# A change to a kernel

A Trainium2 kernel in Tile for eight cores. Each change is traced through the code before it is run; then its result is given, and at the end why.

## The inputs

From the reference program:

~~~python
D_MODEL = 1024
BATCH = 1
SEQ = 512
DEPTH = 1
DEC_BATCH = 1
DEC_SEQ = 1024
PAST_LEN = 128
D_CONV = D_MODEL // 2
D_HYENA = D_MODEL // 2
CONV_KERNEL = 31
SHORT_KERNEL = 3
HYENA_ORDER = 2
N_BANDS = 16
FILTER_EMB = 1 + 2 * N_BANDS
FILTER_HIDDEN = 64
N_DIRS = 2
D_FF = 4 * D_MODEL
N_MOD = 6
LN_EPS = 1e-5
DECAY_TARGET = 1e-2
FAST_DECAY_PCT = 0.3
SLOW_DECAY_PCT = 1.5
MAX_DECAY = math.log(DECAY_TARGET) / FAST_DECAY_PCT
MIN_DECAY = math.log(DECAY_TARGET) / SLOW_DECAY_PCT
IN_WIDTH = 2 * D_CONV + (HYENA_ORDER + 1) * D_HYENA + 2 * D_MODEL
DEEPNORM_ALPHA = (2.0 * DEPTH) ** 0.25
DEEPNORM_BETA = (8.0 * DEPTH) ** -0.25
kernel_name = "conditioned_conformer_hyena_hybrid_encoder"
_first_inputs = setup_float32
_narrow_inputs = setup_float32
~~~

The reference program's inputs, by name, type and shape, before any split over the cores:

~~~text
x_prompt: bfloat16 [1, 512, 1024]
x_sample: bfloat16 [1, 1024, 1024]
c_prompt: bfloat16 [1, 1024]
c_sample: bfloat16 [1, 1024]
w_ada: bfloat16 [1, 1024, 6144]
b_ada: bfloat16 [1, 6144]
w_in: bfloat16 [1, 1024, 4608]
conv_dw_w: bfloat16 [1, 31, 512]
conv_dw_b: bfloat16 [1, 512]
conv_ln_g: bfloat16 [1, 512]
conv_ln_b: bfloat16 [1, 512]
conv_pw_w: bfloat16 [1, 512, 1024]
hy_short_w: bfloat16 [1, 3, 1536]
hy_short_b: bfloat16 [1, 1536]
hy_ffn_w1: bfloat16 [1, 33, 64]
hy_ffn_b1: bfloat16 [1, 64]
hy_sin_freq: bfloat16 [1, 64]
hy_ffn_w2: bfloat16 [1, 64, 64]
hy_ffn_b2: bfloat16 [1, 64]
hy_ffn_w3: bfloat16 [1, 64, 2048]
hy_skip: bfloat16 [1, 2, 512]
hy_out_w: bfloat16 [1, 512, 1024]
w_out: bfloat16 [1, 1024, 1024]
ln1_g: bfloat16 [1, 1024]
ln1_b: bfloat16 [1, 1024]
mlp_w1: bfloat16 [1, 1024, 4096]
mlp_b1: bfloat16 [1, 4096]
mlp_w2: bfloat16 [1, 4096, 1024]
mlp_b2: bfloat16 [1, 1024]
ln2_g: bfloat16 [1, 1024]
ln2_b: bfloat16 [1, 1024]
~~~

## The kernel

This version passes the check below. Parts that the changes do not touch are left out, as marked.

~~~python
import math
import ml_dtypes
import numpy as np
import concourse.bass as bass
import concourse.tile as tile
from concourse import mybir
BF = mybir.dt.bfloat16
F32 = mybir.dt.float32
I32 = mybir.dt.int32
ALU = mybir.AluOpType
ACT = mybir.ActivationFunctionType
NCORE = 8
GROUPS = [list(range(NCORE))]
ALPHA = 2.0 ** 0.25
# ... lines 15 to 52 stand in the diff
CLEAR = 2.0 ** 60
ALPHA_HI = 1.1875
TWO_PI_HI = 6.28125
TWO_PI_LO = 2 * math.pi - 6.28125
def input_shard_spec():
# ... lines 58 to 69 left out
def _consts():
# ... lines 71 to 91 left out
    parts = []
# ... lines 93 to 97 left out
    mx, mn = math.log(1e-2) / 0.3, math.log(1e-2) / 1.5
    deltas = np.abs(np.linspace(mn, mx, 512))
    dec = np.zeros((8, 128, 12, 2, 64))
# ... lines 101 to 113 left out
    idx = np.zeros((8, 128, 8), np.int32)
# ... lines 115 to 137 left out
    misc = np.zeros((8, 128, 640), f)
    misc[:, :, 0:128] = np.eye(128)
    for r in range(8):
        st = -1 if r >= 4 else 1
# ... lines 142 to 146 left out
    pair = np.zeros((128, 128), f)
    pair[np.arange(128), np.arange(128)] = 0.5
    pair[np.arange(128), (np.arange(128) + 64) % 128] = 0.5
    out["pair"] = pair
    sel = np.zeros((16, 8, 128))
# ... lines 152 to 157 left out
def kernel(tc, ins, outs):
    nc = tc.nc
    V, S, G, PE, SY = nc.vector, nc.scalar, nc.gpsimd, nc.tensor, nc.sync
# ... lines 161 to 168 left out
        tc.manual_schedule(engines={mybir.EngineType.Pool, mybir.EngineType.SP}),
    ):
        def T(shape, dt, name, t0=0, t1=999):
            return cp.tile(list(shape), dt, name=name, tag=name, offset=PLACE[name])
# ... lines 173 to 181 left out
        PA, PB, PC = mkps(ppa, "psa"), mkps(ppb, "psb"), mkps(ppc, "psc")
# ... lines 183 to 186 left out
        idx = T([128, 12], I32, "idx")
        SY.dma_start(out=idx[:], in_=K["idx"][bass.ds(pid, 1)].rearrange("o p k -> (o p) k"))
        crow = T([16, 128], BF, "crow", 0, 8)
        SY.dma_start(out=crow[0:8], in_=ins["c_sample"][0].rearrange("(k d) -> k d", d=128))
        SY.dma_start(out=crow[8:16], in_=ins["c_prompt"][0].rearrange("(k d) -> k d", d=128))
        misc = T([128, 640], BF, "misc")
        S.dma_start(out=misc[:], in_=K["misc"][bass.ds(pida, 1)].rearrange("o p k -> (o p) k"))
# ... lines 194 to 196 left out
        wada1 = T([128, 8, 256], BF, "wada1", 0, 12)
        SY.dma_start(out=wada1[:], in_=wsrc[:, :, bass.ds(pid * 256, 256)])
        warm = T([1, 2], F32, "warm", 0, 8)
# ... lines 200 to 212 left out
        one2 = T([1, 2], BF, "one2", 0, 50)
        V.memset(one2[:], 1.0)
        hall = T([128, 8, 96], BF, "hall")
        rcvS = T([128, 8, 192], BF, "rcvS")
        rcvP = T([64, 8, 192], BF, "rcvP")
        mall1 = T([16, 256], BF, "mall1")
        cm = tc.collective(replica_groups=GROUPS, shared_outs=[mall1[:]], sems=1)
# ... lines 220 to 223 left out
        R2 = T([124, 128], BF, "R2", 0, 20)
        shr = T([36, 128], BF, "shr", 0, 20)
        gather(shr[:], ins["hy_short_w"][0].rearrange("t (b c) -> (t b) c", c=128), 6, 36)
        gather(R2[:], ins["conv_dw_w"][0].rearrange("t (b c) -> (t b) c", c=128), 5, 124)
        w1r = T([33, 64], BF, "w1r", 0, 20)
        S.dma_start(out=w1r[:], in_=ins["hy_ffn_w1"][0])
# ... lines 230 to 235 left out
        wf = T([4, 33, 64], BF, "wf", 0, 20)
        S.dma_start(out=wf[0:3].rearrange("a k c -> a (k c)"),
                    in_=ins["hy_ffn_w1"][0].rearrange("k c -> (k c)").partition_broadcast(3))
        brow1 = T([1, 256], BF, "brow1", 0, 12)
        S.dma_start(out=brow1[:], in_=ins["b_ada"][0, bass.ds(pida * 256, 256)].unsqueeze(0))
        queue = []
        wt = {}
        def wq(name, shape, *loads):
            queue.append((name, shape, loads))
        def issue(n=1):
            for _ in range(n):
                if queue:
                    name, shape, loads = queue.pop(0)
                    t = wp.tile(shape, BF, name="w_" + name, tag="w")
                    for dst, src in loads:
                        SY.dma_start(out=dst(t), in_=src)
                    wt[name] = t
        def cols(src, c0, n=2):
# ... lines 254 to 277 left out
        R1 = T([47, 128], BF, "R1", 0, 20)
# ... lines 279 to 282 left out
        SY.dma_start(out=R1[0:32], in_=r128("mlp_b1"))
        SY.dma_start(out=R1[32:36], in_=r128("conv_dw_b"))
        SY.dma_start(out=R1[36:40], in_=r128("conv_ln_g"))
        SY.dma_start(out=R1[40:44], in_=r128("conv_ln_b"))
        w2b = T([128, 64], BF, "w2b", 0, 30)
        w3s = T([128, 4, 64], BF, "w3s", 0, 45)
# ... lines 289 to 292 left out
        sbias = T([1, 1536], BF, "sbias", 0, 32)
        SY.dma_start(out=sbias[:], in_=ins["hy_short_b"][:, :])
        one128 = T([1, 128], BF, "one128", 0, 32)
# ... lines 296 to 298 left out
        sc = T([128, 16], BF, "sc", 0, 40)
        S.activation(sc[:], pc[:, 0:16], ACT.Silu)
        def modrows(tag, w, brow, n, t0, t1):
            pm = PC("pm" + tag)
            for k in range(8):
                PE.matmul(pm[0:2, 0:n], lhsT=sc[:, k::8], rhs=w[:, k, :], start=(k == 0), stop=False)
            PE.matmul(pm[0:2, 0:n], lhsT=one2[:], rhs=brow[:], start=False, stop=True)
            row = T([2, n], BF, "mrow" + tag, t0, t1)
            S.activation(row[:], pm[0:2, 0:n], ACT.Copy)
            return row
        def modsend(tag, row, n):
            out = T([16, n], BF, "mall" + tag)
            with tc.collective(replica_groups=GROUPS, shared_outs=[out[:]], sems=1) as cc:
                inc = cc.remote_dma_broadcast_einops(out[:], row[:], remote_sem=cc.sems[0], repeat="R s c -> S (R s) c")
                cc.wait_inc(cc.sems[0], inc, acquire=[out[:]])
            return out
        def modcols(tag, rows, n):
            p = PB("pmt" + tag)
            for j in range(n):
                PE.matmul(p[:, 16 * j:16 * j + 16], lhsT=rows[:, 128 * j:128 * j + 128], rhs=ident[0:16, 0:16], start=True, stop=True)
            c = T([128, n, 8, 2], F32, "mc" + tag)
            V.tensor_copy(c[:].rearrange("p a b c -> p (a b c)"), p[:, 0:16 * n])
            c1 = T([128, n, 8, 2], F32, "mcp" + tag)
# ... lines 322 to 338 stand in the diff
            mv = stats_of([x[:, 0:512], x[:, 512:1024]], n, name, 0)
            rs = rstd_of(mv[0:n, 1:2], n, name, 0)
            xn = xw[:, 2 + i]
            V.tensor_scalar(xn[0:n], x[0:n], mv[0:n, 0:1], rs[0:n], ALU.subtract, ALU.mult)
            return xn
        def xtrans(xn):
            pT = [PA(f"x{i}_p", BF) for i in range(2)]
            for i, n in enumerate((128, 124)):
                for k in range(8):
                    c0 = 252 * (k % 4) + 128 * i
                    PE.transpose(pT[k // 4][:, c0:c0 + n], xn[i][0:n, 128 * k:128 * k + 128], ident[0:n, 0:n])
            return pT
        w1h = T([33, 64], F32, "w1h", 0, 12)
        V.tensor_scalar(w1h[:], w1r[:], GRID, GRID, ALU.add, ALU.subtract)
        w1hb = T([33, 64], BF, "w1hb", 0, 20)
        V.tensor_copy(w1hb[:], w1h[:])
        w1l = T([33, 64], BF, "w1l", 0, 20)
        V.tensor_tensor(w1l[:], w1r[:], w1h[:], ALU.subtract)
        S.dma_start(out=wf[3:4].rearrange("a k c -> a (k c)"), in_=w1l[:])
        fb = T([128, 96, 100], F32, "fb", 0, 30)
        V.memset(fb[:, :, 0:1], CLEAR)
        V.memset(fb[:, :, 1:2], -CLEAR)
        def dots(k0):
            m = min(33, k0 + 5) - k0
            pa, pb = PC(f"fs{k0}"), PB(f"fd{k0}")
            for k in range(k0, k0 + m):
                cs = slice(96 * (k - k0), 96 * (k - k0) + 96)
                for g in range(2):
                    PE.matmul(pa[64 * g:64 * g + 64, cs], lhsT=w1hb[0:k + 1], rhs=zh[0:k + 1, g, :], start=True, stop=True)
                for g in range(2):
# ... lines 369 to 378 stand in the diff
        def layer(layer, hl):
            hsrc = fb[:, :, 98]
            if layer:
                p = PC("fl2")
                PE.matmul(p[:, 0:96], lhsT=w2f[:], rhs=hl[:], start=True, stop=True)
                hsrc = p[:, 0:96]
            arg = T([128, 96], F32, f"arg{layer}", 0, 36)
            V.tensor_scalar(arg[:], hsrc, c1[:, 44 + layer:45 + layer], c1[:, 46:47], ALU.add, ALU.mult)
            tmp = T([128, 96], F32, f"tmp{layer}", 0, 36)
            V.tensor_scalar(tmp[:], arg[:], 1.0 / (2 * math.pi), MAGIC, ALU.mult, ALU.add)
            V.tensor_scalar(tmp[:], tmp[:], MAGIC, None, ALU.subtract)
            V.scalar_tensor_tensor(arg[:], tmp[:], -TWO_PI_HI, arg[:], ALU.mult, ALU.add)
            V.scalar_tensor_tensor(arg[:], tmp[:], -TWO_PI_LO, arg[:], ALU.mult, ALU.add)
# ... lines 392 to 398 left out
        mrow1 = modrows("1", wada1, brow1, 256, 0, 14)
        inc = cc1.remote_dma_broadcast_einops(mall1[:], mrow1[:], remote_sem=cc1.sems[0], repeat="R s c -> S (R s) c")
        cc1.wait_inc(cc1.sems[0], inc, acquire=[mall1[:]])
        cm.__exit__(None, None, None)
        cm2 = tc.collective(replica_groups=GROUPS, shared_outs=[hall[:], rcvS[:], rcvP[:]], sems=3)
        cc2 = cm2.__enter__()
        dots(0)
        pT = xtrans(xn)
        dots(5)
        dots(10)
        hold2 = T([1, 32], BF, "hold2", 0, 14)
        SY.dma_start(out=hold2[:], in_=mall1[0:1, 0:32])
        issue(5)
        dec = T([128, 12, 1, 128], BF, "dec", 0, 45)
        SY.dma_start(out=dec[:].rearrange("p a b c -> p (a b c)"),
                     in_=K["dec"][bass.ds(pid, 1)].rearrange("o p k -> (o p) k"))
        skipb = T([128, 2, 64], BF, "skipb", 0, 55)
        SY.dma_start(out=skipb[:], in_=ins["hy_skip"][0][:, bass.ds(pid * 64, 64)].partition_broadcast(128))
        cfs = wp.tile([128, 4, 1024], BF, name="cfs", tag="w")
        SY.dma_start(out=cfs[:], in_=K["cf_s"][:, :, :])
        issue(3)
        cfip = wp.tile([128, 3072], BF, name="cfip", tag="w")
        cfp = cfip[0:64, 0:2048].rearrange("p (r k) -> p r k", r=4)
        cip = cfip[:, 2048:3072].rearrange("p (b t) -> p b t", b=4)
        SY.dma_start(out=cfp, in_=K["cf_p"][:, :, :])
        SY.dma_start(out=cip, in_=K["ci_p"][:, :, :])
        sel = T([16, 8, 128], BF, "sel", 0, 110)
        SY.dma_start(out=sel[:], in_=K["sel"][:, :, :])
# ... lines 427 to 446 stand in the diff
        PE.transpose(pr[:, 256:292], shr[:], ident[0:36, 0:36])
        shc = T([128, 36], F32, "shc", 0, 30)
        V.tensor_copy(shc[:], pr[:, 256:292])
        c1 = T([128, 48], F32, "c1")
        V.tensor_copy(c1[:, 0:47], pr[:, 0:47])
        dwc = T([128, 124], F32, "dwc", 0, 65)
        V.tensor_scalar(dwc[:], pr[:, 128:252], 0.5, None, ALU.mult)
        dsh = T([128, 3, 12, 128], BF, "dsh", 4, 32)
        def short_taps(g, eng):
            for b in range(4 * g, 4 * g + 4):
                for s in range(3):
                    col = shc[:, 12 * s + b:12 * s + b + 1]
                    if eng is V:
                        V.tensor_scalar(dsh[:, s, b, :], ident, col, None, ALU.mult)
                    else:
                        S.activation(dsh[:, s, b, :], ident, ACT.Copy, scale=col)
        hyT = T([128, 12, 224], BF, "hyT", 12, 32)
        sndS = T([128, 8, 3, 64], BF, "sndS", 12, 36)
        sndP = T([64, 8, 3, 64], BF, "sndP", 12, 36)
        ddw = [None] * 4
        def build_taps(b, j0, j1):
            if j0 == 0:
                ddw[b] = dp.tile([128, 31, 128], BF, name=f"ddw{b}", tag="dd")
            for j in range(j0, j1):
                S.activation(ddw[b][:, j, :], ident, ACT.Copy, scale=dwc[:, 4 * j + b:4 * j + b + 1])
# ... lines 472 to 478 stand in the diff
            bg = sbias[:, 512 * g:512 * g + 512]
            for b in range(4):
                PE.matmul(pS[:, 128 * b:128 * b + 128], lhsT=one128[:], rhs=bg[:, 128 * b:128 * b + 128], start=True, stop=False)
                for s in range(3):
                    PE.matmul(pS[:, 128 * b:128 * b + 128], lhsT=hyT[:, 4 * g + b, s:s + 128], rhs=dsh[:, s, 4 * g + b, :],
                              start=False, stop=(s == 2))
            for b in range(4):
                PE.matmul(pP[0:64, 128 * b:128 * b + 128], lhsT=one128[:, 0:64], rhs=bg[:, 128 * b:128 * b + 128], start=True, stop=False)
                for s in range(3):
                    PE.matmul(pP[0:64, 128 * b:128 * b + 128], lhsT=hyT[:, 4 * g + b, 158 + s:222 + s],
                              rhs=dsh[:, s, 4 * g + b, :], start=False, stop=(s == 2))
            for p, snd, n in ((pS, sndS, 128), (pP, sndP, 64)):
                S.activation(snd[:, :, g, :], p[0:n].rearrange("p (a c) -> p a c", c=64), ACT.Copy)
# ... lines 492 to 511 left out
        w2f = T([128, 128], F32, "w2f", 0, 32)
        V.memset(w2f[:], 0.0)
        for h in range(2):
            V.tensor_copy(w2f[64 * h:64 * h + 64, 64 * h:64 * h + 64], w2b[64 * h:64 * h + 64])
# ... lines 516 to 518 left out
        i0 = cc2.remote_dma_broadcast_einops(hall[:], hl[:], remote_sem=cc2.sems[0], repeat="R p c -> S p R c")
        i1 = cc2.remote_dma_broadcast_einops(rcvS[:], sndS[:].rearrange("p a g c -> p a (g c)"), remote_sem=cc2.sems[1],
                                            rearrange="R p S c -> S p R c")
        i2 = cc2.remote_dma_broadcast_einops(rcvP[:], sndP[:].rearrange("p a g c -> p a (g c)"), remote_sem=cc2.sems[2],
                                            rearrange="R p S c -> S p R c")
        cc2.wait_inc(cc2.sems[0], i0, acquire=[hall[:]])
        cc2.wait_inc(cc2.sems[1], i1, acquire=[rcvS[:]])
# ... lines 526 to 532 stand in the diff
        brow2 = T([1, 512], BF, "brow2", 0, 40)
        SY.dma_start(out=brow2[:], in_=ins["b_ada"][0, bass.ds(pid * 512 + 2048, 512)].unsqueeze(0))
        cis = wp.tile([128, 8, 512], BF, name="cis", tag="w")
# ... lines 536 to 549 stand in the diff
        tga = T([128, 16, 192], BF, "tga", 36, 90)
        def gate(i, u):
            w = wt[f"g{i}"]
            p = PB(f"g{i}{u}")
            for v in range(2):
                for k in range(8):
                    PE.matmul(p[:, 192 * v:192 * v + 192], lhsT=w[:, k, 128 * (2 * u + v):128 * (2 * u + v) + 128],
                              rhs=hM[:, k, :], start=(k == 0), stop=(k == 7))
            S.activation(tga[:, 4 * i + 2 * u:4 * i + 2 * u + 2].rearrange("p a c -> p (a c)"), p[:, 0:384],
                         ACT.Tanh, scale=0.5)
            if u:
                issue(1)
        a1 = T([128, 4, 192], BF, "a1", 45, 76)
        da = T([128, 2, 222], F32, "da", 45, 70)
        def dtaps(j0, j1):
            for j in range(j0, j1):
                for b in (2, 3):
                    wj = dwc[:, 4 * j + b:4 * j + b + 1]
                    acc = da[:, b - 2, :]
                    if j == 0:
                        V.tensor_scalar(acc, pd[:, b, 0:222], wj, c1[:, 32 + b:33 + b], ALU.mult, ALU.add)
                    elif j < 30:
                        V.scalar_tensor_tensor(acc, pd[:, b, j:j + 222], wj, acc, ALU.mult, ALU.add)
                    else:
                        for d0, c0, n in ((0, 0, 128), (128, 158, 64)):
                            V.scalar_tensor_tensor(a1[:, b, d0:d0 + n], pd[:, b, j + c0:j + c0 + n], wj, da[:, b - 2, c0:c0 + n],
                                                   ALU.mult, ALU.add)
# ... lines 577 to 582 left out
        ones = T([128, 128], BF, "ones", 0, 90)
        V.memset(ones[:], 1.0 / 512)
        onesf = T([128, 128], F32, "onesf", 0, 90)
# ... lines 586 to 634 left out
        hd = T([128, 12, 2, 128], BF, "hd", 32, 50)
# ... lines 636 to 643 left out
        sd = T([128, 2, 24, 64], BF, "sd", 36, 55)
# ... lines 645 to 650 left out
        def spectra(tag, nb, fsm, mm, hook):
            F = T([128, 4, nb, 2, 64], BF, "F" + tag, 36, 57)
            nj = nb
            for b in range(nb):
                hook(b)
                p = PC(f"F{tag}{b}")
                for kind in range(4):
                    for j in range(nj):
                        PE.matmul(p[:, 128 * kind:128 * kind + 128], lhsT=fsm(kind, j, b),
                                  rhs=mm(kind, j), start=(j == 0), stop=(j == nj - 1))
                V.scalar_tensor_tensor(F[:, 0, b].rearrange("p o c -> p (o c)"), skipb[:].rearrange("p o c -> p (o c)"),
                                       1.0 / (256 * nb), p[:, 0:128], ALU.mult, ALU.add)
                S.activation(F[:, 1:4, b].rearrange("p q o c -> p q (o c)"),
                             p[:, 128:512].rearrange("p (q c) -> p q c", q=3), ACT.Copy)
            return F
        def combine(tag, nb, F):
            H1 = T([128, 2, 2 * nb, 2, 64], BF, "H1" + tag, 36, 76)
            H2 = T([128, 2, 2 * nb, 2, 64], BF, "H2" + tag, 36, 76)
            lo, hi = slice(0, nb), slice(nb, 2 * nb)
            for o in range(2):
                Ce, Co, Se, So = (F[:, q, :, o, :] for q in range(4))
                for dst1, dst2, a, b_, op in (
                    (H1[:, o, lo, 0], H2[:, o, hi, 1], Ce, Co, ALU.add),
                    (H1[:, o, hi, 0], H2[:, o, lo, 1], Ce, Co, ALU.subtract),
                    (H2[:, o, lo, 0], H1[:, o, hi, 1], So, Se, ALU.add),
                    (H2[:, o, hi, 0], H1[:, o, lo, 1], So, Se, ALU.subtract),
                ):
                    V.tensor_tensor(dst1, a, b_, op)
                    S.activation(dst2, dst1, ACT.Copy)
            return H1, H2
        def mm_of(base, nj):
            def f(kind, j):
                blk = (kind % 2) * 6 + base + j
# ... lines 684 to 700 stand in the diff
        HP = combine("p", 2, FP)
        uP = lc_u("p", 0, eP, 64, 2, cfp)
        avb(1)
        issue(2)
        mall2 = modsend("2", modrows("2", wada2, brow2, 512, 0, 50), 512)
        issue(4)
# ... lines 707 to 715 stand in the diff
        lc_q("s", 0, yS, rcvS[:, :, 64:128], z0[0][:], 128, 4, cis)
        eS = lc_e("s", z0[0][:], 128)
# ... lines 718 to 724 stand in the diff
        issue(1)
        gate(1, 0)
        build_taps(1, 10, 20)
# ... lines 728 to 734 stand in the diff
        cc3 = cm3.__enter__()
        i0 = cc3.remote_dma_broadcast_einops(rz[0][:], z1[0][:], remote_sem=cc3.sems[0], rearrange="R p S c -> S p R c")
        lc_q("p", 1, yP, rcvP[:, :, 128:192], z1[1][:], 64, 2, cip)
        i1 = cc3.remote_dma_broadcast_einops(rz[1][:], z1[1][:], remote_sem=cc3.sems[1], rearrange="R p S c -> S p R c")
        cc3.wait_inc(cc3.sems[0], i0, acquire=[rz[0][:]])
        cc3.wait_inc(cc3.sems[1], i1, acquire=[rz[1][:]])
        cm3.__exit__(None, None, None)
        issue(2)
# ... lines 743 to 750 stand in the diff
        xc = T([128, 4, 192], BF, "xc", 50, 80)
        V.tensor_tensor(xc[:], a1[:], bc(pmn[:, 0:192].unsqueeze(1), [128, 4, 192]), ALU.subtract)
        sq = T([128, 4, 192], BF, "sq", 50, 80)
        V.tensor_tensor(sq[:], xc[:], xc[:], ALU.mult)
        pvr = PB("pvr")
        for i, (c0, n) in enumerate(((0, 128), (128, 64))):
            for b in range(4):
                PE.matmul(pvr[0:n, i:i + 1], lhsT=sq[:, b, c0:c0 + n], rhs=ones[:, 0:1], start=(b == 0), stop=(b == 3))
        vr = T([128, 2], F32, "vr", 30, 80)
        V.memset(vr[:], 1.0)
        V.tensor_scalar(vr[:, 0:1], pvr[:, 0:1], EPS, None, ALU.add)
        V.tensor_scalar(vr[0:64, 1:2], pvr[0:64, 1:2], EPS, None, ALU.add)
        rs5 = T([128, 2], F32, "rs5", 30, 80)
        G.tensor_tensor(rs5[:], vr[:], bc(mhalf, [128, 2]), ALU.pow)
        dg = T([128, 192], F32, "dg", 50, 80)
# ... lines 766 to 771 stand in the diff
        xn5 = T([128, 4, 192], BF, "xn5", 50, 80)
        V.tensor_tensor(xn5[:], xc[:], bc(prs[:, 0:192].unsqueeze(1), [128, 4, 192]), ALU.mult)
        aT = T([128, 4, 192], BF, "aT", 55, 85)
        for b in range(4):
            S.activation(aT[:, b, :], xn5[:, b, :], ACT.Silu, bias=c1[:, 40 + b:41 + b], scale=c1[:, 36 + b:37 + b])
        order.__exit__(None, None, None)
        mA = T([128, 8, 192], BF, "mA", 55, 95)
        mT = T([128, 8, 192], BF, "mT", 80, 100)
        for i in range(4):
            p = PB(f"ya{i}")
            for v in range(2):
                d = 2 * i + v
                for k in range(4):
                    PE.matmul(p[:, 192 * v:192 * v + 192], lhsT=wt["pw"][:, k, 128 * d:128 * d + 128], rhs=aT[:, k, :],
                              start=(k == 0), stop=(k == 3))
# ... lines 787 to 806 stand in the diff
            V.tensor_tensor(t[:], row["G2", s][:], row["mlp_b2", s][:], ALU.mult)
            gb2.append(t)
        zT = T([128, 4, 192], BF, "zT", 80, 95)
        for i, (n, c0) in enumerate(((128, 0), (64, 128))):
            p = PA(f"zt{n}", BF)
# ... lines 812 to 814 left out
            V.tensor_copy(zT[:, :, c0:c0 + n], p[:, 0:512].rearrange("p (b c) -> p b c", c=128)[:, :, 0:n])
        for c0, n, per in ((128, 64, 8), (0, 128, 4)):
            for d0 in range(0, 8, per):
                p = PA(f"yb{c0}{d0}")
                for v in range(per):
                    d = d0 + v
                    for k in range(4):
                        PE.matmul(p[:, n * v:n * v + n], lhsT=wt["ho"][:, k, 128 * d:128 * d + 128], rhs=zT[:, k, c0:c0 + n],
                                  start=(k == 0), stop=(k == 3))
                mb = T([128, per, n], BF, f"mb{c0}{d0}", 80, 95)
                V.scalar_tensor_tensor(mb[:], tga[:, 8 + d0:8 + d0 + per, c0:c0 + n], 1.0,
                                       p[:].rearrange("p (a c) -> p a c", c=n), ALU.add, ALU.mult)
                V.tensor_tensor(mT[:, d0:d0 + per, c0:c0 + n], mb[:], mA[:, d0:d0 + per, c0:c0 + n], ALU.add)
        issue(1)
        def norm_stats(z, s, name, t):
            if s == 0:
                mv = stats_of(z, 128, name, t)
                mu, rs = mv[:, 0:1], rstd_of(mv[:, 1:2], 128, name, t)
# ... lines 833 to 854 stand in the diff
        pre = [None, None]
        for s in (1, 0):
            W = 1024 if s == 0 else 512
            t0 = 94 - 8 * s
            if s == 0:
                parts = []
                for m in range(2):
                    p = PA(f"wo{m}")
                    for k in range(8):
                        PE.matmul(p[:], lhsT=mT[:, k, 0:128], rhs=wt[f"wo{m}"][:, k, :], start=(k == 0), stop=(k == 7))
                    parts.append(p)
            else:
                p = PB("woP")
                for k in range(8):
                    for m in range(2):
                        PE.matmul(p[64 * m:64 * m + 64, :], lhsT=mT[:, k, 128:192], rhs=wt[f"wo{m}"][:, k, :], start=(k == 0), stop=(k == 7))
                parts = [p]
            za = T([128, W], F32, f"za{s}", t0, t0 + 14)
            for m, p in enumerate(parts):
                cs = slice(512 * m, 512 * m + 512)
# ... lines 875 to 886 stand in the diff
            for k in range(W // 128):
                PE.transpose(p[:, 128 * k:128 * k + 128], hn[:, 128 * k:128 * k + 128], perm[s])
                for k2, src, c0, n in ([(k, 128 * k, 0, 128)] if s == 0 else
                                       [(k + 4 * a, 128 * k + 64 * a, 128, 64) for a in range(2)]):
                    if k2 % 2:
                        V.tensor_scalar(h2[:, k2, c0:c0 + n], p[:, src:src + n], sl(k2), sh(k2), ALU.mult, ALU.add)
                    else:
                        S.activation(h2[:, k2, c0:c0 + n], p[:, src:src + n], ACT.Identity, bias=sh(k2), scale=sl(k2))
            V.scalar_tensor_tensor(x1[:], x1[:], ALPHA, gb2[s][:], ALU.mult, ALU.add)
            xq = T([128, W], BF, f"xq{s}", t0)
            for m in range(W // 512):
                px = PC(f"xq{s}{m}")
                cs = slice(512 * m, 512 * m + 512)
                PE.matmul(px[:], lhsT=perm[s], rhs=x1[:, cs], start=True, stop=True)
                S.activation(xq[:, cs], px[:], ACT.Copy)
            pre[s] = xq
        f = T([128, 32, 192], BF, "fT", 98, 150)
        pools = [PA, PB]
        cnt = [0]
        def mlp1(js, c0, n):
# ... lines 907 to 925 left out
        issue(4)
        every = (T([128, 8, 1024], BF, "everyS", 100, 170), T([128, 8, 512], BF, "everyP", 100, 170))
        for s in range(2):
            W = 1024 if s == 0 else 512
            zf = T([128, W], F32, f"z2{s}", 126 + 10 * s, 160)
            if s == 0:
                pz = [PA(f"m2S{m}") for m in range(2)]
                for js, ms in ((range(24), (0, 1)), (range(24, 32), (0,)), (range(24, 32), (1,))):
                    for j in js:
                        for m in ms:
                            PE.matmul(pz[m][:], lhsT=f[:, j, 0:128], rhs=wt[f"m2_{j // 4}"][:, j % 4, 512 * m:512 * m + 512],
                                      start=(j == 0), stop=(j == 31))
                for m in range(2):
                    cs = slice(512 * m, 512 * m + 512)
                    V.tensor_tensor(zf[:, cs], pz[m][:], row["G2", s][:, cs], ALU.mult)
                    V.tensor_tensor(zf[:, cs], zf[:, cs], pre[s][:, cs], ALU.add)
            else:
                pz = PB("m2P")
                for j in range(32):
                    for m in range(2):
                        PE.matmul(pz[64 * m:64 * m + 64, :], lhsT=f[:, j, 128:192], rhs=wt[f"m2_{j // 4}"][:, j % 4, 512 * m:512 * m + 512],
                                  start=(j == 0), stop=(j == 31))
# ... lines 948 to 956 stand in the diff
                cc4 = cm4.__enter__()
            inc = cc4.remote_dma_broadcast_einops(ev, o[:], remote_sem=cc4.sems[s], repeat="R p c -> S p R c")
            cc4.wait_inc(cc4.sems[s], inc, acquire=[ev])
            if s == 1:
                cm4.__exit__(None, None, None)
            if s == 0:
                dst = outs[1][0].rearrange("(r p) c -> p r c", p=128)
                SY.dma_start(out=dst[:, 0:4, :], in_=ev[:, 0:4, :])
                S.dma_start(out=dst[:, 4:8, :], in_=ev[:, 4:8, :])
            else:
                dst = outs[0][0].rearrange("(r p) c -> p r c", p=64)
                for a, eng in ((0, SY), (1, S)):
                    eng.dma_start(out=dst[:, :, 512 * a:512 * a + 512], in_=ev[64 * a:64 * a + 64])
~~~

## The check

Each version is built for the chip and then run in the instruction-level simulator with its race detector on. The run must end, and the outputs must be finite and agree with the reference within bounds. A version can fail by a data race, a semaphore race, a deadlock, NaN or inf, wrong values, a read of memory that it has not written, or a refusal by the build. The simulator fills memory that was never written with NaN and refuses most reads of bytes that still belong to an earlier tile. Tile gives a tile its slot at its first write; tiles of one tag take their slots in the order in which the code first writes them, while other ready work may be reordered; a deadlock over slots is found when the kernel is built.

## Change 1, to the kernel above

~~~diff
--- before.py
+++ after.py
@@ -15,38 +15,38 @@
 EPS = 1e-5
 WBUFS = 13
 PLACE = {
-    "fb": 0, "fT": 0, "tga": 0, "rcvS": 38400, "hT": 41472, "dsh": 45568,
-    "sel": 54784, "hM": 6144, "r_ln2_b": 12288, "everyS": 14336, "misc": 56832, "rcvP": 58112,
-    "r_ln2_g": 30720, "hyT": 61184, "r_ln1_b": 14336, "h2T": 32768, "a1": 9216, "rp_ln2_g": 35840,
-    "r_ln1_g": 16384, "everyP": 36864, "H1s": 18432, "rp_ln2_b": 45568, "xq0": 46592, "da": 22528,
-    "sd": 24320, "hall": 66560, "G21": 48640, "sbias": 68096, "pd": 32768, "H2s": 46592,
-    "rp_ln1_b": 10752, "sndS": 71168, "Us": 50688, "H1p": 24320, "r_mlp_b2": 52736, "dec": 74240,
-    "G20": 49664, "xrS": 26368, "rzP": 34784, "H2p": 28416, "xq1": 51712, "zS1": 36864,
-    "rp_mlp_b2": 61184, "xrP": 41472, "Ys": 62208, "M2s": 64256, "M1s": 66304, "wf": 77312,
-    "mall2": 68352, "rzS": 69376, "sndP": 81536, "pair": 84608, "dwc": 85120, "EOp": 70400,
-    "mT": 18432, "Fs": 62208, "zP1": 71424, "EOs": 72448, "zS0": 77312, "Yp": 73472,
-    "zP0": 78336, "hd": 10752, "rp_ln1_g": 74496, "mA": 21504, "rl2": 52736, "gb20": 28416,
-    "G10": 36864, "rl0": 53760, "z20": 54784, "rl1": 58880, "w3s": 85632, "wada1": 41472,
-    "Qsp": 42496, "c1": 86144, "yys": 43520, "brow2": 79360, "M2p": 75520, "ones": 30464,
-    "Up": 80384, "onesf": 86336, "Qss": 44544, "z21": 32768, "zT": 6144, "Fp": 66304,
-    "gb21": 7680, "M1p": 81408, "G11": 9216, "skipb": 86848, "yyp": 79360, "idx": 87104,
-    "one128": 87168, "hn0": 21504, "aT": 24576, "za0": 52736, "mall1": 86336, "n30_zn": 52736,
-    "n10_zn": 23552, "o0": 58880, "za1": 38912, "x10": 40960, "x11": 43008, "sq": 28416,
-    "xc": 38912, "hn1": 44032, "mrow2": 26368, "mb1280": 24576, "xn5": 42496, "mc2": 26112,
-    "R1": 87424, "n31_zn": 12288, "o1": 13312, "dg": 40448, "mcp2": 30464, "mb04": 46592,
-    "mb00": 44032, "R2": 87680, "n11_zn": 47616, "shr": 87936, "w2b": 88192, "w1hb": 88320,
-    "shc": 88448, "tg0": 16896, "tg2": 16896, "tg3": 17408, "arg0": 77312, "brow1": 45568,
-    "hl0": 77696, "w2f": 78080, "tmp0": 78592, "tg1": 11776, "arg1": 78976, "one2": 88608,
-    "mrow1": 46080, "sc": 88640, "tmp1": 80384, "crow": 46592, "hl1": 80768, "w1h": 46848,
-    "w1r": 47104, "mc1": 88672, "mcp1": 88800, "w1l": 47232, "n10_st": 25600, "hold2": 88928,
-    "n21_st": 8704, "n11_st": 8768, "n31_st": 14336, "n30_st": 34816, "n20_st": 25664, "xA_st": 47360,
-    "hold3": 80960, "xB_st": 47424, "n10_rs": 25728, "n31_mv": 14400, "n20_rs": 25760, "n21_nb": 8832,
-    "rs5": 11776, "n11_nv": 8864, "n21_mv": 8896, "vr": 11808, "xA_ve": 47488, "n31_nb": 14432,
-    "n11_mv": 8928, "n10_mv": 25792, "warm": 46080, "n10_ve": 25824, "n31_rs": 14464, "n20_ve": 25856,
-    "n20_nb": 25888, "xB_mv": 47520, "n11_ve": 8960, "n31_ve": 14496, "n30_mv": 34880, "n10_nb": 25920,
-    "xB_ve": 47552, "n21_mm": 8992, "n11_mm": 9024, "n21_nv": 9056, "n31_nv": 14528, "xA_mv": 47584,
-    "n11_rs": 9088, "n21_ve": 9120, "xB_rs": 47616, "n21_rs": 9152, "n20_mv": 25952, "n30_nb": 34912,
-    "xA_rs": 47648, "n11_nb": 9184, "n31_mm": 14560, "n30_rs": 34944, "n30_ve": 34976,
+    "everyS": 0, "everyP": 16384, "fb": 0, "fT": 24576, "tga": 0, "rcvP": 38400,
+    "rcvS": 41472, "dsh": 44544, "hM": 6144, "r_ln2_g": 44544, "r_ln2_b": 46592, "sel": 53760,
+    "misc": 55808, "hyT": 57088, "h2T": 36864, "H2s": 9216, "H1s": 13312, "G20": 39936,
+    "pd": 17408, "sbias": 62464, "dec": 65536, "r_ln1_g": 19424, "r_ln1_b": 21472, "hT1": 68608,
+    "hT0": 70656, "xrS": 48640, "da": 23520, "rp_ln2_g": 50688, "rp_ln2_b": 51712, "a1": 25312,
+    "wf": 72704, "xq0": 41984, "sndP": 76928, "sndS": 80000, "r_mlp_b2": 26848, "pair": 83072,
+    "sd": 26848, "hall": 83584, "G21": 52736, "Us": 32992, "Ys": 28896, "H2p": 35040,
+    "H1p": 57088, "rzP": 37088, "rzS": 59136, "xq1": 53760, "mT": 9216, "zP1": 52736,
+    "zS1": 60160, "rp_ln1_g": 30944, "M2s": 61184, "rp_ln1_b": 31968, "M1s": 63232, "Fs": 19424,
+    "xrP": 65280, "mall2": 66304, "G10": 12288, "dwc": 85120, "rp_mlp_b2": 67328, "rl1": 54784,
+    "EOp": 72704, "z20": 55808, "EOs": 73728, "mA": 14336, "gb20": 57088, "wada1": 44544,
+    "zP0": 74752, "onesf": 75776, "hd": 9216, "rl2": 48640, "zS0": 76288, "Yp": 77312,
+    "Up": 78336, "rl0": 49664, "c1": 85632, "brow2": 85824, "M2p": 79360, "M1p": 80384,
+    "w3s": 86848, "Qss": 68352, "yys": 69376, "Qsp": 70400, "yyp": 71424, "Fp": 44544,
+    "za0": 0, "z21": 36864, "G11": 23520, "ones": 38112, "zT": 17408, "gb21": 24544,
+    "x10": 4096, "skipb": 87360, "xc": 28896, "idx": 87616, "hn0": 6144, "aT": 32992,
+    "one128": 87680, "za1": 6144, "o0": 48640, "n10_zn": 14336, "n30_zn": 59904, "mall1": 85824,
+    "sq": 34528, "mc2": 44032, "mcp2": 44288, "xn5": 38368, "x11": 8192, "hn1": 25568,
+    "dg": 36064, "w2b": 87936, "mrow2": 19424, "o1": 38912, "shr": 86336, "R2": 86592,
+    "n11_zn": 26592, "n31_zn": 39936, "mb1280": 8192, "mb00": 27616, "mb04": 28640, "R1": 88064,
+    "brow1": 48640, "shc": 88320, "w1hb": 88480, "w2f": 72704, "mrow1": 49152, "tg2": 15360,
+    "tg3": 15872, "tg0": 15360, "tg1": 20448, "one2": 88608, "sc": 88640, "arg0": 73216,
+    "arg1": 73600, "crow": 49664, "tmp0": 73984, "tmp1": 74368, "hl0": 74752, "hl1": 75136,
+    "w1h": 49920, "w1r": 50176, "mc1": 88672, "mcp1": 88800, "w1l": 50304, "xA_st": 50432,
+    "xB_st": 50496, "n10_st": 16384, "n20_st": 16448, "n30_st": 38912, "n11_st": 18944, "n21_st": 19008,
+    "n31_st": 40960, "hold2": 88928, "hold3": 75328, "n11_mm": 19072, "n21_mm": 19104, "n10_mv": 16512,
+    "n10_rs": 16544, "n30_mv": 38976, "n30_rs": 39008, "n31_mm": 41024, "xA_mv": 50560, "xB_mv": 50592,
+    "vr": 24544, "n11_mv": 19136, "n21_mv": 19168, "n20_mv": 16576, "n31_mv": 41056, "xA_rs": 50624,
+    "xB_rs": 50656, "rs5": 24576, "n11_rs": 19200, "n21_rs": 19232, "n20_rs": 16608, "n31_rs": 41088,
+    "warm": 49152, "xA_ve": 50688, "xB_ve": 50720, "n11_nv": 19264, "n11_ve": 19296, "n21_nv": 19328,
+    "n21_ve": 19360, "n10_ve": 16640, "n10_nb": 16672, "n20_ve": 16704, "n30_ve": 39040, "n30_nb": 39072,
+    "n31_nv": 41120, "n31_ve": 41152,
 }
 MAGIC = 1.5 * 2.0 ** 23
 GRID = 1.5 * 2.0 ** 13
@@ -322,17 +322,17 @@
             V.tensor_scalar(c1[:].rearrange("p a b c -> p (a b c)"), p[:, 0:16 * n], 1.0, None, ALU.add)
             return c, c1
         def rstd_of(var, n, name, t):
-            ve = T([128, 1], F32, name + "_ve", t, t + 14)
+            rs = T([128, 1], F32, name + "_rs", t, t + 14)
+            ve = T([128, 1], F32, name + "_ve")
             V.tensor_scalar(ve[0:n], var, EPS, None, ALU.add)
-            rs = T([128, 1], F32, name + "_rs", t, t + 14)
             G.tensor_tensor(rs[0:n], ve[0:n], mhalf[0:n], ALU.pow)
             return rs
         def stats_of(parts, n, name, t, w=1024):
             st = T([128, 2, 6], F32, name + "_st", t, t + 14)
             for i, z in enumerate(parts):
                 V.bn_stats(st[0:n, i, :], z[0:n])
-            mv = T([128, 2], F32, name + "_mv", t, t + 14)
-            V.bn_aggr(mv[0:n], st[0:n, 0:len(parts)])
+            mv = T([128, 3], F32, name + "_mv", t, t + 14)
+            V.bn_aggr(mv[0:n, 0:2], st[0:n, 0:len(parts)])
             return mv
         def xstats(i):
             name, x, n = (("xA", xA, 128), ("xB", xB, 124))[i]
@@ -369,10 +369,11 @@
                     PE.matmul(pb[64 * g:64 * g + 64, cs], lhsT=wf[:, k, :], rhs=zf[k // 17][:, k % 17, g, :], start=True, stop=True)
             va, vb = (p[:, 0:96 * m].rearrange("p (k c) -> p k c", c=96) for p in (pa, pb))
             at = lambda o, m: fb[:, :, 3 * k0 + o:3 * (k0 + m - 1) + o + 1:3].rearrange("p c k -> p k c")
-            S.activation(at(2, m), vb, ACT.Copy)
-            S.activation(at(3, m), va, ACT.Copy)
             mn = m if k0 + m < 33 else m - 1
-            V.tensor_scalar(at(4, mn), va[:, 0:mn], -1.0, None, ALU.mult)
+            for own, other, inst in (("A", "V", S.activation(at(2, m), vb, ACT.Copy)), ("A", "V", S.activation(at(3, m), va, ACT.Copy)),
+                                     ("V", "A", V.tensor_scalar(at(4, mn), va[:, 0:mn], -1.0, None, ALU.mult))):
+                tc.declare_no_dep(inst.ins, group="fb" + other, reason="strided elements of one tile that do not overlap")
+                tc.add_to_no_dep_group("fb" + own, inst.ins)
         def scan(q):
             v = fb[:, 24 * q:24 * q + 24, :].rearrange("p c a -> p (c a)")
             V.tensor_tensor_scan(v[:, 0::2], v[:, 0::2], v[:, 1::2], 0.0, ALU.add, ALU.add)
@@ -427,20 +428,21 @@
         pair = T([128, 128], F32, "pair", 0)
         SY.dma_start(out=pair[:], in_=K["pair"][:, :])
         mc1, mcp1 = modcols("1", mall1, 2)
-        hT = T([128, 8, 256], BF, "hT", 8, 64)
+        hTs = [T([128, 4, 256], BF, f"hT{i}") for i in range(2)]
+        hT = [hTs[k // 4][:, k % 4, :] for k in range(8)]
         for k in range(8):
             sh = lambda s: mc1[:, k % 2, k // 2, s:s + 1]
             sl = lambda s: mcp1[:, k % 2, 4 + k // 2, s:s + 1]
             for c0, n, q in ((0, 158, 0), (158, 94, 1)):
-                o, z = hT[:, k, c0:c0 + n], pT[k // 4][:, 252 * (k % 4) + c0:252 * (k % 4) + c0 + n]
-                if k in (1, 4, 6):
+                o, z = hT[k][:, c0:c0 + n], pT[k // 4][:, 252 * (k % 4) + c0:252 * (k % 4) + c0 + n]
+                if k >= 4:
                     S.activation(o, z, ACT.Identity, bias=sh(q), scale=sl(q))
                 else:
                     V.tensor_scalar(o, z, sl(q), sh(q), ALU.mult, ALU.add)
         for m, cA, st in ((maskl, 0, 158), (maskr, 143, 94)):
             for c0 in (cA, cA + st):
-                a1 = hT[:, :, c0:c0 + 15]
-                V.tensor_scalar(a1, a1, m, None, ALU.mult)
+                for t in hTs:
+                    V.tensor_scalar(t[:, :, c0:c0 + 15], t[:, :, c0:c0 + 15], m, None, ALU.mult)
         pr = PB("pr", BF)
         PE.transpose(pr[:, 0:47], R1[:], ident[0:47, 0:47])
         PE.transpose(pr[:, 128:252], R2[:], ident[0:124, 0:124])
@@ -472,7 +474,7 @@
         def hyb(g, b):
             p = PA(f"hy{g}{b}")
             for k in range(8):
-                PE.matmul(p[:, 0:224], lhsT=wt[f"hy{g}"][:, k, 128 * b:128 * b + 128], rhs=hT[:, k, 14:238], start=(k == 0), stop=(k == 7))
+                PE.matmul(p[:, 0:224], lhsT=wt[f"hy{g}"][:, k, 128 * b:128 * b + 128], rhs=hT[k][:, 14:238], start=(k == 0), stop=(k == 7))
             S.activation(hyT[:, 4 * g + b, :], p[:, 0:224], ACT.Copy)
         def short(g):
             pS, pP = PB(f"shS{g}"), PB(f"shP{g}")
@@ -526,7 +528,7 @@
         cc2.wait_inc(cc2.sems[2], i2, acquire=[rcvP[:]])
         cm2.__exit__(None, None, None)
         hold3 = T([1, 32], BF, "hold3", 0, 14)
-        SY.dma_start(out=hold3[:], in_=sndP[0:1, 0, 0, 0:32])
+        SY.dma_start(out=hold3[:], in_=rcvP[0:1, 0, 0:32])
         issue(1)
         wada2 = wp.tile([128, 8, 512], BF, name="wada2", tag="w")
         SY.dma_start(out=wada2[:], in_=wsrc[:, :, bass.ds(pid * 512 + 2048, 512)])
@@ -536,14 +538,15 @@
         SY.dma_start(out=cis[:], in_=K["ci_s"][:, :, :])
         issue(3)
         hM = T([128, 8, 192], BF, "hM", 10, 70)
-        V.tensor_copy(hM[:, :, 0:128], hT[:, :, 15:143])
-        V.tensor_copy(hM[:, :, 128:192], hT[:, :, 173:237])
+        for i, t in enumerate(hTs):
+            V.tensor_copy(hM[:, 4 * i:4 * i + 4, 0:128], t[:, :, 15:143])
+            V.tensor_copy(hM[:, 4 * i:4 * i + 4, 128:192], t[:, :, 173:237])
         pd = T([128, 4, 252], BF, "pd", 20, 70)
         def avb(b):
             pv, pg = PB(f"av{b}"), PB(f"ag{b}")
             for p, w in ((pg, wt["ag"]), (pv, wt["av"])):
                 for k in range(8):
-                    PE.matmul(p[:, 0:252], lhsT=w[:, k, 128 * b:128 * b + 128], rhs=hT[:, k, 0:252], start=(k == 0), stop=(k == 7))
+                    PE.matmul(p[:, 0:252], lhsT=w[:, k, 128 * b:128 * b + 128], rhs=hT[k][:, 0:252], start=(k == 0), stop=(k == 7))
             tg = T([128, 252], BF, f"tg{b}", 20, 50)
             S.activation(tg[:], pg[:, 0:252], ACT.Tanh, scale=0.5)
             V.scalar_tensor_tensor(pd[:, b, :], tg[:], 1.0, pv[:, 0:252], ALU.add, ALU.mult)
@@ -684,17 +687,8 @@
                 return sd[:, kind // 2, 2 * blk:2 * blk + 2, :].rearrange("p o c -> p (o c)")
             return f
         fst = (wt["fs0"], wt["fs1"])
-        FS = spectra("s", 4, lambda q, j, b: fst[q // 2][:, q % 2, j, 128 * b:128 * b + 128], mm_of(0, 4), lambda b: dtaps(2 * b, 2 * b + 2))
+        FS = spectra("s", 4, lambda q, j, b: fst[q // 2][:, q % 2, j, 128 * b:128 * b + 128], mm_of(0, 4), lambda b: dtaps(b, b + 1))
         FP = spectra("p", 2, lambda q, j, b: wt["fsp"][:, q, j, 128 * b:128 * b + 128], mm_of(4, 2), lambda b: None)
-        row = {}
-        for n in ("ln1_g", "ln1_b", "mlp_b2", "ln2_g", "ln2_b"):
-            t = T([128, 1024], BF, "r_" + n, 76)
-            SY.dma_start(out=t[:], in_=ins[n][0].partition_broadcast(128))
-            row[n, 0] = t
-            t2 = T([128, 512], BF, "rp_" + n, 76)
-            for a in range(2):
-                SY.dma_start(out=t2[64 * a:64 * a + 64], in_=ins[n][0, 512 * a:512 * a + 512].partition_broadcast(64))
-            row[n, 1] = t2
         rz = (T([128, 8, 64], BF, "rzS", 36, 95), T([64, 8, 64], BF, "rzP", 36, 95))
         HS = combine("s", 4, FS)
         uS = lc_u("s", 0, eS, 128, 4, cfs)
@@ -707,9 +701,19 @@
         yS = lc_m("s", 0, uS, 4, HS)
         yP = lc_m("p", 0, uP, 2, HP)
         build_taps(0, 16, 31)
-        dtaps(8, 12)
+        dtaps(4, 10)
         gate(0, 0)
         gate(0, 1)
+        issue(1)
+        row = {}
+        for n in ("ln1_g", "ln1_b", "mlp_b2", "ln2_g", "ln2_b"):
+            t = T([128, 1024], BF, "r_" + n, 76)
+            SY.dma_start(out=t[:], in_=ins[n][0].partition_broadcast(128))
+            row[n, 0] = t
+            t2 = T([128, 512], BF, "rp_" + n, 76)
+            for a in range(2):
+                SY.dma_start(out=t2[64 * a:64 * a + 64], in_=ins[n][0, 512 * a:512 * a + 512].partition_broadcast(64))
+            row[n, 1] = t2
         xr = (T([128, 1024], BF, "xrS", 46, 112), T([128, 512], BF, "xrP", 46, 104))
         gather(xr[0][:], xs, 3, 128)
         gather(xr[1][:], xp.rearrange("t (a c) -> (t a) c", a=2), 4, 128)
@@ -718,7 +722,7 @@
         lc_q("p", 0, yP, rcvP[:, :, 64:128], z0[1][:], 64, 2, cip)
         eP = lc_e("p", z0[1][:], 64)
         gate(1, 1)
-        dtaps(12, 16)
+        dtaps(10, 15)
         build_taps(1, 0, 10)
         uS = lc_u("s", 1, eS, 128, 4, cfs)
         uP = lc_u("p", 1, eP, 64, 2, cfp)
@@ -728,7 +732,7 @@
         gate(2, 0)
         yS = lc_m("s", 1, uS, 4, HS)
         yP = lc_m("p", 1, uP, 2, HP)
-        dtaps(16, 22)
+        dtaps(15, 22)
         dwb(0)
         lc_q("s", 1, yS, rcvS[:, :, 128:192], z1[0][:], 128, 4, cis)
         cm3 = tc.collective(replica_groups=GROUPS, shared_outs=[rz[0][:], rz[1][:]], sems=2)
@@ -743,8 +747,24 @@
         build_taps(1, 20, 31)
         gate(2, 1)
         dtaps(22, 31)
+        def gate_rows(gi):
+            gname = ("G1", "G2")[gi]
+            for s in range(2):
+                t = T([128, 1024 if s == 0 else 512], BF, f"{gname}{s}", 76, 999 if gi else 110)
+                for n in range(2):
+                    p = PC(f"{gname}{s}{n}")
+                    lw = sel[:, 4 * gi + 2 * s + n, :]
+                    if s == 0:
+                        PE.matmul(p[:], lhsT=lw, rhs=mall2[:], start=True, stop=True)
+                        S.activation(t[:, 512 * n:512 * n + 512], p[:], ACT.Copy)
+                    else:
+                        PE.matmul(p[:], lhsT=lw, rhs=mall2[:], start=True, stop=True)
+                        S.activation(t[64 * n:64 * n + 64], p[64 * n:64 * n + 64], ACT.Copy)
+                row[gname, s] = t
+        mc2, mcp2 = modcols("2", mall2, 4)
         gate(3, 0)
         dwb(1)
+        gate_rows(0)
         pmn = PB("pmn")
         for b in range(4):
             PE.matmul(pmn[:, 0:192], lhsT=ones[:], rhs=a1[:, b, :], start=(b == 0), stop=(b == 3))
@@ -766,6 +786,7 @@
         V.tensor_scalar(dg[:, 0:128], ident, rs5[:, 0:1], None, ALU.mult)
         V.tensor_scalar(dg[0:64, 128:192], ident[0:64, 0:64], rs5[0:64, 1:2], None, ALU.mult)
         gate(3, 1)
+        gate_rows(1)
         prs = PB("prs")
         PE.matmul(prs[:, 0:128], lhsT=onesf[:], rhs=dg[:, 0:128], start=True, stop=True)
         PE.matmul(prs[:, 128:192], lhsT=onesf[0:64], rhs=dg[0:64, 128:192], start=True, stop=True)
@@ -787,20 +808,6 @@
             fl = lambda t: t[:, 2 * i:2 * i + 2].rearrange("p a c -> p (a c)")
             V.scalar_tensor_tensor(fl(mA), fl(tga), 1.0, p[:, 0:384], ALU.add, ALU.mult)
         issue(1)
-        mc2, mcp2 = modcols("2", mall2, 4)
-        for gi, gname in enumerate(("G1", "G2")):
-            for s in range(2):
-                t = T([128, 1024 if s == 0 else 512], BF, f"{gname}{s}", 76, 999 if gi else 110)
-                for n in range(2):
-                    p = PC(f"{gname}{s}{n}")
-                    lw = sel[:, 4 * gi + 2 * s + n, :]
-                    if s == 0:
-                        PE.matmul(p[:], lhsT=lw, rhs=mall2[:], start=True, stop=True)
-                        S.activation(t[:, 512 * n:512 * n + 512], p[:], ACT.Copy)
-                    else:
-                        PE.matmul(p[:], lhsT=lw, rhs=mall2[:], start=True, stop=True)
-                        S.activation(t[64 * n:64 * n + 64], p[64 * n:64 * n + 64], ACT.Copy)
-                row[gname, s] = t
         gb2 = []
         for s in range(2):
             t = T([128, 1024 if s == 0 else 512], BF, f"gb2{s}", 76, 116)
@@ -833,22 +840,27 @@
             else:
                 mv = stats_of(z, 128, name, t, 512)
                 V.scalar_tensor_tensor(mv[:, 1:2], mv[:, 0:1], mv[:, 0:1], mv[:, 1:2], ALU.mult, ALU.add)
+                V.tensor_scalar(mv[:, 2:3], mv[:, 0:1], -1.0, None, ALU.mult)
                 p = PC(name + "_pr")
-                PE.matmul(p[:, 0:2], lhsT=pair[:], rhs=mv[:], start=True, stop=True)
-                mm = T([128, 2], F32, name + "_mm", t, t + 14)
-                V.tensor_copy(mm[:], p[:, 0:2])
+                PE.matmul(p[:, 0:3], lhsT=pair[:], rhs=mv[:], start=True, stop=True)
+                mm = T([128, 3], F32, name + "_mm", t, t + 14)
+                V.tensor_copy(mm[:], p[:, 0:3])
                 nv = T([128, 1], F32, name + "_nv", t, t + 14)
-                V.scalar_tensor_tensor(nv[:], mm[:, 0:1], mm[:, 0:1], mm[:, 1:2], ALU.mult, ALU.subtract)
-                V.tensor_scalar(nv[:], nv[:], -1.0, None, ALU.mult)
+                V.scalar_tensor_tensor(nv[:], mm[:, 0:1], mm[:, 2:3], mm[:, 1:2], ALU.mult, ALU.add)
                 mu, rs = mm[:, 0:1], rstd_of(nv[:], 128, name, t)
-            nb = T([128, 1], F32, name + "_nb", t, t + 14)
-            V.tensor_scalar(nb[:], mu, rs[:], -1.0, ALU.mult, ALU.mult)
-            return rs, nb
-        def affine(parts, s, rs, nb, gn, bn, name, t, dst):
+            return mu, rs
+        def affine(parts, s, mu, rs, gn, bn, name, t, dst):
             zn = T([128, 512 * len(parts)], BF, name + "_zn", t, t + 14)
             for m, z in enumerate(parts):
                 cs = slice(512 * m, 512 * m + 512)
-                S.activation(zn[:, cs], z, ACT.Identity, bias=nb[:], scale=rs[:])
+                if m:
+                    nb = T([128, 1], F32, name + "_nb", t, t + 14)
+                    V.tensor_scalar(nb[:], mu, rs[:], -1.0, ALU.mult, ALU.mult)
+                    S.activation(zn[:, cs], z, ACT.Identity, bias=nb[:], scale=rs[:])
+                else:
+                    V.tensor_scalar(zn[:, cs], z, mu, rs[:], ALU.subtract, ALU.mult)
+            for m, z in enumerate(parts):
+                cs = slice(512 * m, 512 * m + 512)
                 V.tensor_tensor(zn[:, cs], zn[:, cs], row[gn, s][:, cs], ALU.mult)
                 V.tensor_tensor(dst[:, cs], zn[:, cs], row[bn, s][:, cs], ALU.add)
         h2 = T([128, 8, 192], BF, "h2T", 95, 125)
@@ -875,12 +887,12 @@
                 V.tensor_tensor(za[:, cs], p[:], row["G1", s][:, cs], ALU.mult)
                 V.scalar_tensor_tensor(za[:, cs], xr[s][:, cs], ALPHA, za[:, cs], ALU.mult, ALU.add)
             parts = [za[:, 512 * m:512 * m + 512] for m in range(W // 512)]
-            rs, nb = norm_stats(parts, s, f"n1{s}", t0)
+            mu, rs = norm_stats(parts, s, f"n1{s}", t0)
             x1 = T([128, W], BF, f"x1{s}", t0, t0 + 20)
-            affine(parts, s, rs, nb, "ln1_g", "ln1_b", f"n1{s}", t0, x1)
-            rs, nb = norm_stats([x1[:, 512 * m:512 * m + 512] for m in range(W // 512)], s, f"n2{s}", t0)
+            affine(parts, s, mu, rs, "ln1_g", "ln1_b", f"n1{s}", t0, x1)
+            mu, rs = norm_stats([x1[:, 512 * m:512 * m + 512] for m in range(W // 512)], s, f"n2{s}", t0)
             hn = T([128, W], BF, f"hn{s}", t0, t0 + 14)
-            V.tensor_scalar(hn[:], x1[:], rs[:], nb[:], ALU.mult, ALU.add)
+            V.tensor_scalar(hn[:], x1[:], mu, rs[:], ALU.subtract, ALU.mult)
             p = (PA if s == 0 else PB)(f"h2{s}", BF)
             sh = lambda k: mc2[:, k % 4, 2 + k // 4, s:s + 1]
             sl = lambda k: mcp2[:, k % 4, 4 + k // 4, s:s + 1]
@@ -948,9 +960,9 @@
                 V.tensor_tensor(zf[:], pz[:], row["G2", s][:], ALU.mult)
                 V.tensor_tensor(zf[:], zf[:], pre[s][:], ALU.add)
             parts = [zf[:, 512 * m:512 * m + 512] for m in range(W // 512)]
-            rs, nb = norm_stats(parts, s, f"n3{s}", 128 + 10 * s)
+            mu, rs = norm_stats(parts, s, f"n3{s}", 128 + 10 * s)
             o = T([128, W], BF, f"o{s}", 128 + 10 * s, 160)
-            affine(parts, s, rs, nb, "ln2_g", "ln2_b", f"n3{s}", 128 + 10 * s, o)
+            affine(parts, s, mu, rs, "ln2_g", "ln2_b", f"n3{s}", 128 + 10 * s, o)
             ev = every[s][:]
             if s == 0:
                 cm4 = tc.collective(replica_groups=GROUPS, shared_outs=[every[0][:], every[1][:]], sems=2)
~~~

### Trace

1. Hunks in order.
- `PLACE`: new byte offsets for every fixed tile; `hT` becomes `hT0`/`hT1`; `n20_nb`, `n21_nb`, `n11_nb`, `n31_nb` vanish.
- `rstd_of`, `stats_of`: tile calls reordered; `mv` is `[128, 3]`.
- `dots`: three evacuations of PSUM tiles `pa`, `pb` into `fb`, placed in no-dep groups `fbA`, `fbV`.
- `hTs`: two tiles; ScalarE takes k>=4, VectorE k<4; masks, `hyb`, `avb`, `hM` follow.
- `hold3` reads `rcvP`.
- `dtaps` cut differently; `row` loads moved later with an extra `issue(1)`.
- `gate_rows` and `mc2` moved ahead of `gate(3, 0)`.
- `norm_stats`, `affine`, `hn`: algebra changed.

2. Does every tile name have a place? `affine` makes `_nb` only `if m:`, so only with two parts: `n10_nb`, `n30_nb`, both listed. `n11`, `n21`, `n31` need st, mv, mm, nv, ve, rs; all are present. `n20` needs st, mv, ve, rs; present.

3. Is the new variance right? `pair` averages rows p and p+64. `mv[:, 2:3]` is -mean, so `mm[:, 2]` is -M, and `mm[:, 0]*mm[:, 2]+mm[:, 1]` = E - M², the same variance as the old multiply, subtract and negate. For s=1 all 128 rows of the three `mv` columns are written before the matmul: `bn_aggr` into `0:2`, then `2:3`. The one-part sums `p[:, 0:3]` match the copy into `[128, 3]`. The other users take `mv[0:n, 0:1]` and `mv[0:n, 1:2]`, so the third column stays unread there.

4. `affine` with two parts: m=0 gives (z-mu)*rs on VectorE; m=1 gives rs*z + nb with nb = -mu*rs, written before the ScalarE read. Both halves of `zn` exist before the second loop. `hn` is the same formula. Values are kept.

5. `hT`: k=0 goes to `hTs[0][:, 0, :]`, k=3 to `[:, 3, :]`, k=4 to `hTs[1][:, 0, :]`, k=7 to `[:, 3, :]`. PSUM `pT[k // 4]` now has one reader engine per bank. The masks visit both tiles at 0, 158, 143 and 237, 15 columns each, ending at 252; columns 252 to 255 are unwritten, but `hyb` reads 14:238, `avb` 0:252 and `hM` stops at 237. No unwritten column is read.

6. `dtaps`: b=0..3 give taps 0-3, then 4-10, 10-15, 15-22, 22-31. All 31 are run once and in order; j=0 initialises `da`.

7. Placement, first the moved rows. `r_ln2_g` 44544-46592 lies on `dsh` and `Fp` (2048 B); `combine("p")`, the reader of `Fp`, is earlier. `r_ln1_g` 19424-21472 and `r_ln1_b` 21472-23520 lie on `Fs` (4096 B), `tg1` and `mrow2`; their last uses precede too. `r_mlp_b2`, `rp_ln1_g` and `rp_ln1_b` lie on `sd` 26848-32992, but `Ys` occupies 28896-30944, so `rp_ln1_g` at 30944 abuts it exactly. `rp_mlp_b2` 67328-68352 lies in `dec` after `mall2` ends at 67328. No row waits for a reader that stands behind it.

8. The moved gate rows. `G10` 12288-14336 lies on `H2s` and `H1s`, last read by `lc_m("s", 1, ...)`, earlier. `G11` 23520-24544 lies on `da`, whose last read is `dtaps(22, 31)`, earlier. `G20` 39936-41984 lies on `rcvP` and `rcvS`, last read by the order-1 `lc_q` calls, earlier. `G21` 52736 lies on `zP1`, sent in `cc3` before. `mc2` 44032 lies in `rcvS`, also finished. `sel` 53760-55808 meets `xq1` and `rl1` only afterwards. `row` is defined before `gate_rows` runs.

9. The tail. `everyS` 0-16384 covers `za0`, `x10`, `mT`, `G10`; `everyP` 16384-24576 covers `zT`, `r_ln1_*`, `G11`. All are finished before `cm4`. `fT` 24576-36864 follows `gb21` and `hn1`, both read before the MLP. `z20` 55808-59904 covers `misc` and `gb20`, finished too. `pair` at 83072 is alone by then.

10. Could SP stall for ever? `hold3` reads `rcvP[0:1, 0, 0:32]` after the acquire; the sends feeding it need only loads issued earlier on SP. The extra `issue(1)` takes one more of 13 `w` slots ahead of the rows; the queue contents are left out, so this slot count cannot be formed.

11. `dots`. For k0=0, m=5: `at(2)` writes columns 2,5,..14; `at(3)` 3,..15; `at(4)` 4,..16. For k0=15 the starts are 47, 48, 49. For k0=30, m=3, mn=2: 92,95,98; 93,96,99; 94,97. Residues modulo 3 differ, so no byte of `fb` is written twice. The memsets and `scan` join no group and keep their edges.

12. The remaining question in `dots`: ScalarE `at(3)` and VectorE `at(4)` both read `va`, one PSUM bank. The Trainium skill's PSUM page says two engines reading one bank × quadrant at once collide. Does `declare_no_dep` also lift the bank order between them? The declaration names instructions and its stated reason is `fb` elements alone. If it lifts everything, ScalarE's `at(2)` on `pb` runs beside VectorE on `pa`, then `at(3)` may meet it: a conflict. No printed line says the bank edge goes; the access is read against read, and no value can change by it.

13. Weighing: arithmetic, names, places and order hold in the printed lines. The riskiest access is the paired read of `va`. What speaks for it is that the group declaration covers the `fb` writes, which are disjoint by step 11, while the bank edge is a separate dependency; this is not certain. A bank conflict there would be the first failure, a slot deadlock the second. The forecast is a pass with moderate confidence.

Verdict before the run: it passes the check (chance of passing: 60 in 100).

### Result

The version failed with a data race.

~~~text
concourse.bass_interp.WorkerRaceCondition: Worker process crashed during simulation: 1 (exit code 1), 2 (exit code 1), 3 (exit code 1), 4 (exit code 1), 5 (exit code 1), 6 (exit code 1), 7 (exit code 1), 8 (exit code 1)
Worker 1 raised bass_rust.PsumBankConflict: PSUM bank conflict (core 0): Activation READ(fs0_237) and the earlier DVE READ(fs0_237) both use PSUM bank 6, partitions 0-31, and nothing orders them: the earlier instruction is DVE instruction #19 and engine Activation is only synchronized with DVE instructions through #8. Two engines may not access one 2048-byte PSUM bank within the same 32-partition quadrant at the same time, reads included and whether or not their bytes overlap (here partitions 0-127 on DVE and 0-127 on Activation): the bank is one single-ported RAM per partition and the hardwar [cut]
Prior Instruction I-261 : DVE TensorScalarPtr wait:S[PE_88]>=28 out=[dt.float32@fb_196_set+4:[[9600, 128], [3, 5], [100, 96]]] in=[dt.float32@fs0_237_set:[[512, 128], [1, 480]], -1] op0=AluOpType.mult reverse0=False op1=AluOpType.bypass reverse1=False apply_transpose=False is_tensor_scalar_addr=False is_scalar_tensor_tensor=False is_tensor_tensor_scan=False negate_second_output=False  update:S[DVE_88]++1 layer=timed_kernel
Current Instruction I-260 : ACT Activation out=[dt.float32@fb_196_set+3:[[9600, 128], [3, 5], [100, 96]]] in=[dt.float32@fs0_237_set:[[512, 128], [1, 480]], 0, 1, 0] func=ActivationFunctionType.Copy  update:S[Activation_88]++1 layer=timed_kernel
Prior Instruction Traceback:
File "kernel.py", line 406, in kernel
dots(0)
File "kernel.py", line 3
~~~

## Trying a fix

Step 12 already found this. In `dots(0)`, I-260, ScalarE's `at(3)`, and I-261, VectorE's `at(4)`, both read `fs0_237`, bank 6, and the groups lift every order between them. This repair keeps that pair ordered while `at(2)`, which reads `pb`, stays free.

~~~diff
--- before.py
+++ after.py
@@ -371,8 +371,9 @@
             at = lambda o, m: fb[:, :, 3 * k0 + o:3 * (k0 + m - 1) + o + 1:3].rearrange("p c k -> p k c")
             mn = m if k0 + m < 33 else m - 1
-            for own, other, inst in (("A", "V", S.activation(at(2, m), vb, ACT.Copy)), ("A", "V", S.activation(at(3, m), va, ACT.Copy)),
+            for own, other, inst in (("A", "V", S.activation(at(2, m), vb, ACT.Copy)),
                                      ("V", "A", V.tensor_scalar(at(4, mn), va[:, 0:mn], -1.0, None, ALU.mult))):
                 tc.declare_no_dep(inst.ins, group="fb" + other, reason="strided elements of one tile that do not overlap")
                 tc.add_to_no_dep_group("fb" + own, inst.ins)
+            S.activation(at(3, m), va, ACT.Copy)
         def scan(q):
             v = fb[:, 24 * q:24 * q + 24, :].rearrange("p c a -> p (c a)")
~~~

`at(3)` now stands after `at(4)` and belongs to no group, so it should wait for VectorE's read of `va`. The two grouped instructions read tiles of different pools, `PB` and `PC`, and write separate residues of `fb`. The added edges all run forward in program order, so no cycle arises. The remaining risk is a fault in the new placement or in the left-out lines that the early stop hid; a pass is more likely than not. Chance of passing: 77 in 100.

The patched version passed the check.

The run confirms that the patched version clears the check, though it was not run on a chip. The patch cures the fault: `at(3)` now stands outside both groups and after `at(4)`, so the two reads of `va` are ordered. It gives up more than the bank needs, since `at(3)` also keeps its `fb` order against `at(4)` of the neighbouring `dots` calls. The overlap of `at(2)` with `at(4)` stays allowed. The other hunks were not tested alone.

## Why change 1 failed

The deciding rule is in the message itself: two engines may not use one PSUM bank within the same quadrant at the same time, reads included. The reason given in `declare_no_dep` concerns only `fb`, whose elements are indeed disjoint, while the declaration covers the whole instruction.

The old code had the same two reads without the declaration, so Tile's own order kept them apart.

A chip can fail here too, when the two reads overlap in time. The Trainium skill's PSUM page reports that a ScalarE read at the same time as a VectorE read of one bank and quadrant raises `PSUM_COLLISION` and mostly returns wrong data.

The trace in hindsight. Step 12 found the exact pair and cited the right rule, then talked it down: "the access is read against read, and no value can change by it". The last clause is false. The PSUM page it cites includes reads against reads and says colliding readers mostly get wrong data.

Step 12 also leaned on "No printed line says the bank edge goes", and step 13 turned that into "the bank edge is a separate dependency". Nothing printed supports a separate edge. The call `tc.declare_no_dep(inst.ins, group=...)` names a whole instruction; `fb` appears only in the group names, and the reason text speaks only of "strided elements of one tile". That was enough to forecast a race.

Step 13's second candidate, a slot deadlock, did not occur: the failing version built and ran into the race, and the patched version completed the check. Step 13's claim that "order" holds in the printed lines falls with step 12. Step 1 has two slips that do not bear on the race: not every tile gets a new offset, since `fb`, `tga`, `hM`, `dwc` and several others keep theirs, and `gate_rows` is only defined ahead of `gate(3, 0)`, while `gate_rows(0)` and `gate_rows(1)` are called after it. The strides of step 11, which keep the `fb` writes disjoint, hold.

To carry over. When a no-dependency declaration is added between instructions on two engines, check every operand of the pair, not only the tile that the reason is about. Two engines that merely read one PSUM bank in the same quadrant still need an order.
